# Gated three-branch attention block with cross-attention, RMS norm and feed-forward network

A Trainium2 kernel in Tile, and a series of changes to it. Each change is traced through the code, then its result is given.

The kernel projects the inputs, spills rows to DRAM, runs cross-attention, the attention of branch a and the attention of branch b in turn, then mixes the gated branches, applies `w_out`, normalizes and runs the feed-forward network. Products with weights split each fp32 operand into a high and a low F32R part and add three matmuls per term; `halves`, `quad` and `rights` arrange blocks so that a 2x2 product needs fewer block products. The tensor engine writes PSUM banks, the scalar and vector engines evacuate them, and gate work is interleaved with attention through `some_blocks`. Tile orders engines and DMAs by the tiles they touch, and each pool tag hands its few slots from one tile to the next when the earlier tile's last access is done. In the second attention part `strict[0]` holds the tensor engine to program order.

## The inputs

The reference program's inputs, by name, type and shape:

~~~text
x: float32 [1, 1024, 1024]
mem: float32 [1, 256, 1024]
norm_mix: float32 [1, 1024]
w_in: float32 [1, 1024, 6656]
w_gate: float32 [1, 1024, 3072]
b_gate: float32 [1, 3072]
a_q_norm: float32 [1, 64]
a_k_norm: float32 [1, 64]
a_lambda_q1: float32 [1, 64]
a_lambda_k1: float32 [1, 64]
a_lambda_q2: float32 [1, 64]
a_lambda_k2: float32 [1, 64]
a_subln: float32 [1, 128]
b_q_norm: float32 [1, 128]
b_k_norm: float32 [1, 128]
mem_norm: float32 [1, 1024]
w_mem_kv: float32 [1, 1024, 1024]
c_q_norm: float32 [1, 128]
c_k_norm: float32 [1, 128]
w_branch: float32 [1, 3, 512, 1024]
w_out: float32 [1, 1024, 1024]
norm_ffn: float32 [1, 1024]
w_ffn_gate: float32 [1, 1024, 2816]
w_ffn_up: float32 [1, 1024, 2816]
w_ffn_down: float32 [1, 2816, 1024]
~~~

## The kernel

This version passes the check below. Parts that the changes do not touch are left out, as marked.

~~~python
import math
from functools import partial
from contextlib import ExitStack
import concourse.bass as bass
import concourse.tile as tile
from concourse import mybir
from concourse.masks import make_identity
from concourse._compat import with_exitstack
F32 = mybir.dt.float32
F32R = mybir.dt.float32r
F16 = mybir.dt.float16
I32 = mybir.dt.int32
AF = mybir.ActivationFunctionType
ALU = mybir.AluOpType
AX = mybir.AxisListType
PSUM = bass.MemoryType.PSUM
DRAM = bass.MemoryType.DRAM
P = 128
D = 1024
T = 1024
KT = D // P
NMEM = 256
AH = 4
BH = 4
DFF = 2816
NF = DFF // P
EPS = 1e-6
LAMBDA_INIT = 0.8 - 0.6
BIG = 1e30
A4 = 16
EV_BUFS = {"g": 5, "s": 4, "c": 2, "ws": 2}
EARLY = 3
NG = 12
C_FIRST, C_STEP, A_FIRST, A_STEP, B_FIRST, B_STEP = 2, 0.375, 18, 1.0, 52, 1.64
C_LAG, A_LAG, B_LAG, END_LAG = 1, 0, 8, 2
A_AHEAD = (0, 1, 1, 1, 1, 1, 0, 0)
JOBS_AHEAD = 2
X_ADD = "10011000 00000000"
X_LOW = "00110001 11101110"
KV_LOW = "1110 0000 0111 1011"
T_LOW = "1101 0101 0101 0101"
GATE_ADD = "11011"
T_ORDER = (("T1", (0, 1, 2, 3)), ("T3", (0, 1, 2)), ("T4", (0, 1, 2, 3)), ("T3", (3,)))
SLOPE_A = [2.0 ** (-8.0 * (i + 1) / AH) for i in range(AH)]
SLOPE_B = [2.0 ** (-8.0 * (i + 1) / 12) for i in range(12)]
UNITS = ([(h, 4 + h) for h in range(4)] + [(8, 9), (10, 11)] + [(12 + n, 24 + n) for n in range(12)]
         + [(36 + h, 40 + h) for h in range(4)] + [(44, 45), (46, 47)])
U_AQK, U_AV, U_BQK, U_BV = 0, 4, 6, 18
PK_NMIX, PK_NMEM, PK_NFFN, PK_BG = 0, 8, 16, 24
PK_AQ, PK_AK, PK_SUB, PK_BQ, PK_BK, PK_CQ, PK_CK = range(48, 55)
PK_LAM = 56
PK_COLS = PK_LAM + 4 * 64
@with_exitstack
def hybrid_block_kernel(ctx: ExitStack, tc: tile.TileContext, xT, memT, w_ab, w_cq, w_kv,
                        w_gate, w_br, w_out, w_fg, w_fu, w_fd, pk_d, strip_d, bias0_d, bias1_d, bias2_d, out):
    nc = tc.nc
    def pool(name, bufs=1, space=None, stack=ctx):
        kw = {} if space is None else {"space": space}
        if space is not DRAM:
            kw["reuse_waits"] = "tile"
        return stack.enter_context(tc.tile_pool(name=name, bufs=bufs, **kw))
    def rsqrt(tp, val, n, shape, names, bufs=None):
        z, t = (tp.tile(shape, F32, name=m, bufs=bufs) for m in names)
        nc.scalar.activation(t, val, AF.Ln, bias=cst[:, {64: 0, 128: 1, D: 3, 0: 4}[n]:][:, :1])
        nc.scalar.activation(z, t, AF.Exp, bias=cst[:, 2:3], scale=-0.5)
        nc.vector.tensor_mul(t, z, z)
        nc.vector.scalar_tensor_tensor(out=t, in0=val, scalar=n * EPS, in1=t, op0=ALU.add, op1=ALU.mult)
        nc.vector.scalar_tensor_tensor(out=z, in0=t, scalar=1.5, in1=z, op0=ALU.subtract, op1=ALU.mult, reverse0=True)
        return z
    nc.scalar.preload_act_table_set("natural_log_exp_and_others")
    dram = pool("dram", space=DRAM)
    V, G = nc.vector, nc.gpsimd
    spill = [dram.tile([P, 4, T], F32, name=f"spill{b}") for b in range(3)]
    const = pool("const")
    ident = const.tile([P, P], F32, name="ident")
    make_identity(nc, ident)
    pk = const.tile([P, PK_COLS], F32, name="pk")
    nc.sync.dma_start(out=pk, in_=pk_d)
    cst = const.tile([P, 5], F32, name="cst")
    for i, v in enumerate((64 * EPS, 128 * EPS, -0.5 * math.log(2.0), D * EPS, 0.0)):
        nc.vector.memset(cst[:, i:i + 1], v)
    ones = const.tile([P, P], F32, name="ones")
    nc.vector.memset(ones, 1.0)
    gk = const.tile([P, 8], F32, name="gk")
# ... lines 85 to 91 left out
    gx, gf = (const.tile([P, KT], F32, name=f"g{m}") for m in "xf")
    for g, col in ((gx, PK_NMIX), (gf, PK_NFFN)):
        nc.vector.tensor_scalar(out=g, in0=pk[:, col:col + KT], scalar1=(2.0 * D) ** 0.5, scalar2=None, op0=ALU.mult)
    lams = const.tile([P, 4], F32, name="lams")
# ... lines 96 to 99 left out
    def load_pieces(src, nk, cols, engs=((nc.scalar.copy, nc.gpsimd),), then=None):
        kp = 512 // cols
        pieces = []
        for k0 in range(0, nk, 2 * kp):
            kn = min(2 * kp, nk - k0)
            raw = wp.tile([P, 1024], F32, name="raw", bufs=3)[:, :kn * cols]
            dma = nc.sync.dma_start(out=raw.rearrange("p (a b) -> p a b", b=cols), in_=src[:, k0:k0 + kn])
            if then:
                in_turn(dma)
                then.pop()()
            for k1 in range(0, kn, kp):
                w = min(kp, kn - k1) * cols
                r = raw[:, k1 * cols:k1 * cols + w]
                wh = wp.tile([P, 512], F32R, name="wh", bufs=8)[:, :w]
                wl = wp.tile([P, 512], F32R, name="wl", bufs=8)[:, :w]
                hi, lo = engs[len(pieces) % len(engs)]
                hi(wh, r)
                lo.tensor_sub(wl, r, wh.bitcast(F32))
                pieces.append((wh, wl))
        def at(k):
            i = (k % kp) * cols
            return [t[:, i:i + cols] for t in pieces[k // kp]]
        return at
    big = pool("big", 16)
    hT = [[big.tile([P, 2, 512], F32R, name="t4") for _ in range(KT)] for _ in range(2)]
    att = ctx.enter_context(ExitStack())
    banks = ExitStack()
    def bank_pools():
        return pool("spp", 3, PSUM, banks), pool("tpp", 2, PSUM, banks), pool("opp", 1, PSUM, banks)
    spp, tpp, opp = bank_pools()
    small = pool("small", 3, stack=att)
    def ps_tile(pl, name):
        return pl.tile([P, 512], F32, name=name)
# ... lines 133 to 144 left out
    def pe(ins):
        return in_turn(ins) if strict[0] else ins
    def matmul(out_, l, r, start=True, stop=True):
        return pe(nc.tensor.matmul(out_, lhsT=l, rhs=r, start=start, stop=stop))
    def transpose(out_, in_):
        return pe(nc.tensor.transpose(out=out_, in_=in_, identity=ident))
    def accumulate(ps, w, r, start, stop):
        (wh, wl), (rh, rl) = w, r
        matmul(ps, wh, rh, start, False)
        matmul(ps, wh, rl, False, False)
        matmul(ps, wl, rh, False, stop)
    def product(ps, w, nk, rhs):
        for k in range(nk):
            accumulate(ps, w(k), rhs(k), k == 0, k == nk - 1)
        return ps
    low = [G]
    def half_products(bank, src, rs, nk):
        n = nk * P
        ps = bank()
        wh = wp.tile([P, 512], F32R, name="wh", bufs=8)[:, :n]
        wl = wp.tile([P, 512], F32R, name="wl", bufs=8)[:, :n]
# ... lines 166 to 168 left out
    def halves(srcs, i, nk):
        raw = wp.tile([P, 1024], F32, name="raw", bufs=3)[:, :2 * nk * P].rearrange("p (a b) -> p a b", a=2)
        srcs(i, raw)
        return raw[:, 0], raw[:, 1]
    def first_block(bank, srcs, rs, nk, u2, c11):
        a11, a12 = halves(srcs, 0, nk)
        nc.scalar.copy(u2, half_products(bank, a11, rs["11"], nk))
        nc.vector.tensor_add(c11, half_products(bank, a12, rs["21"], nk), u2)
    def quad(bank, srcs, rs, nk, outs, sums, u2=None):
        (a11, a12), (a21, a22) = (halves(srcs, i, nk) for i in range(2))
        def prod(src, op):
            return half_products(bank, src, rs[op], nk)
# ... lines 181 to 201 left out
    def split(dst, src, eng):
        nc.scalar.copy(dst[:, 0], src)
        eng.tensor_sub(dst[:, 1], src, dst[:, 0].bitcast(F32))
    def pieces(w):
        return lambda i, dst: nc.sync.dma_start(out=dst.rearrange("p a (k m) -> p (a k) m", m=P), in_=w[i])
    def norm_rows(nat, n, width, eng=nc.gpsimd):
        nat = nat[:, :n]
        seg = 256 // width
        ss = small.tile([P, 16], F32, name="ss")[:, :n * seg]
        for i in range(0, n, 2):
            sq = natp.tile([P, 2, 256], F32, name="sq", bufs=1)
            nc.scalar.activation(sq, nat[:, i:i + 2], AF.Square)
            nc.vector.reduce_sum(ss[:, i * seg:(i + 2) * seg], sq.rearrange("p a (s b) -> p (a s) b", b=width), axis=AX.X)
        rs = rsqrt(small, ss, width, [P, n * seg], [f"n{n * seg}{m}" for m in "zw"])
        v = nat.rearrange("p a (s b) -> p (a s) b", b=width)
        eng.tensor_mul(v, v, rs[:, :, None].broadcast_to([P, n * seg, width]))
    def rows(n):
        return natp.tile([P, 4, 256], F32, name="nat")[:, :n]
    def store(d, c, nat):
        nc.sync.dma_start(out=d[c], in_=nat)
    def load_rows(pl, d, c):
        nat = pl.tile([P, 4, 256], F32, name="nat", bufs=2)
        nc.sync.dma_start(out=nat, in_=d[c])
        return nat
    def transposes(blocks):
        tp = ps_tile(tpp, "tp")
        for i, b in enumerate(blocks):
            transpose(tp[:, i * P:(i + 1) * P], b)
        return tp
    proj = [dram.tile([2, P, 4, 256], F32, name=f"proj{u}") for u in range(len(UNITS))]
    proj_c = [dram.tile([2, P, 4, 256], F32, name=f"projc{u}") for u in range(2)]
    hopd = {(x, k): dram.tile([P, 2, 512], F32, name=f"hop{x}{k}") for x in ("T1", "T3", "T4") for k in range(4)}
    ckd, cvd = (dram.tile([P, 1024], F32, name=f"c{x}d") for x in "kv")
    vd = [dram.tile([16, 64, P], F32, name=f"vd{h}") for h in range(BH)]
    kst = att.enter_context(ExitStack())
    natp = pool("natp", 5, stack=kst)
    kvp = pool("kvp", stack=kst)
    ckT = kvp.tile([P, 4, NMEM], F32, name="ckT")
    cV = kvp.tile([P, 2, 512], F32, name="cV")
    lamp = rows(4)[:, 0, :P].rearrange("p (a d) -> p a d", a=2)
    lamv = pk[:, PK_LAM:PK_LAM + 256].rearrange("p (a b d) -> p a b d", a=2, b=2)
    nc.vector.tensor_mul(lamp, lamv[:, :, 0], lamv[:, :, 1])
    nc.vector.reduce_sum(lams[:, 0:2], lamp, axis=AX.X)
# ... lines 245 to 247 left out
    with ExitStack() as pst:
        tq = pool("tq", 12, stack=pst)
        mT = []
        for k in range(KT // 2):
            t = tq.tile([P, 2, 512], F32R, name="t4")
            mT += [t[:, :, :NMEM], t[:, :, NMEM:]]
        st = pst.enter_context(ExitStack())
        xp = pool("xp", stack=st)
        XE, XL, KVE = ([[(V, G)[int(c)] for c in w] for w in p.split()] for p in (X_ADD, X_LOW, KV_LOW))
        def gained(dst, src, col):
            g = pk[:, col:col + 1]
            nc.scalar.activation(dst[:, 0], src, AF.Copy, scale=g)
            nc.vector.scalar_tensor_tensor(out=dst[:, 1], in0=src, scalar=g, in1=dst[:, 0].bitcast(F32),
                                           op0=ALU.mult, op1=ALU.subtract)
        def load_x(c):
            xs = [xp.tile([P, 2, 512], F32, name="xn", bufs=4) if i < 2 else tq.tile([P, 2, 512], F32, name="t4")
                  for i in range(4)]
            for i, t in enumerate(xs):
                in_turn(nc.sync.dma_start(out=t, in_=xT[i * 2 * P:(i + 1) * 2 * P, c * 512:(c + 1) * 512].rearrange("(a p) t -> p a t", p=P)))
            return [xs[k // 2][:, k % 2] for k in range(KT)]
        def scaled(c, xs):
            acc = xp.tile([P, 512], F32, name="xa")
            for k, x in enumerate(xs):
                sq = xp.tile([P, 512], F32, name="xs", bufs=3) if k else acc
# ... lines 272 to 281 left out
        def load_mem(i):
            in_turn(nc.sync.dma_start(out=ms[i], in_=memT[i * 4 * P:(i + 1) * 4 * P].rearrange("(a p) t -> p a t", p=P)))
            for k in range(4 * i, 4 * i + 4):
                gained(mT[k], ms[i][:, k % 4], PK_NMEM + k)
# ... lines 286 to 312 left out
        def hop(name, pl, ks=range(4)):
            for k in ks:
                x = diffs[name][k]
                t = pl.tile([P, 2, 512], F32R, name="t4")
                split(t, x, (V, G)[int(T_LOW.split()[int(name[1]) - 1][k])])
                hops[name].append(t)
# ... lines 319 to 351 left out
        def bank1():
            turn[0] += 1
            pl, name = ((mmp, "mm"), (spp, "sp"), (spp, "sp"), (mmp, "mm"), (spp, "sp"), (opp, "op"))[turn[0] % 6]
            return ps_tile(pl, name)
        def project2(u):
            raws = []
            for i in range(4):
                pl, name = ((wp, "raw"), (lp, "rawp"))[i % 2]
                r = pl.tile([P, 1024], F32, name=name, bufs=3)
# ... lines 361 to 364 left out
            def put(src):
                ps = []
                for k in range(2):
                    wh = wp.tile([P, 512], F32R, name="wh", bufs=8)
                    wl = wp.tile([P, 512], F32R, name="wl", bufs=8)
# ... lines 370 to 386 left out
            s1, s2 = (lp.tile([P, 1024], F32, name="ws", bufs=3) for _ in range(2))
            us = [wp.tile([P, 2, 256], F32, name="eg", bufs=3) if i % 4 else lp.tile([P, 2, 256], F32, name="pu")
# ... lines 389 to 400 left out
            nc.vector.tensor_sub(s2, a12, s2)
            for j, ps in prod(w, "T2"):
                nc.vector.tensor_add(us[j.start // 2], ps, us[j.start // 2])
            c21 = rows(4)
            for j, ps in prod(put(a11), "T3"):
                nc.vector.tensor_add(c21[:, j], ps, us[j.start // 2])
            c12, c22 = rows(4), rows(4)
            for j, ps in prod(put(s1), "T1"):
                nc.vector.tensor_add(c12[:, j], ps, us[j.start // 2])
                nc.vector.tensor_add(c22[:, j], ps, c21[:, j])
# ... lines 411 to 413 left out
            yield 0, 1, c12
            for j, ps in prod(put(a22), "T4"):
                nc.vector.tensor_sub(c21[:, j], c21[:, j], ps)
            yield 1, 0, c21
        for u in (U_AV, *range(U_AQK, U_AQK + 4, 2), *range(U_BV, U_BV + 6, 2), *range(U_BQK, U_BQK + 12, 2)):
            for i, c, nat in project2(u):
                if u < U_AV:
                    norm_rows(nat, 4, 64)
                elif U_BQK <= u < U_BV:
                    norm_rows(nat, 4, 128)
                store(proj[u + i], c, nat)
                if U_BV <= u < U_BV + BH:
                    nc.sync.dma_start(out=vd[u + i - U_BV].rearrange("(n r) j e -> (r j) n e", r=2)[:, 4 * c:4 * c + 4],
                                      in_=nat[:, :, 0:P])
            if u in (U_BV, U_BV + 2, U_BV + 4):
                x = ("T1", "T3", "T4")[(u - U_BV) // 2]
                for k in range(4):
                    nc.sync.dma_start(out=hopd[x, k], in_=hops[x][k].bitcast(F32))
    kst.close()
    ast = att.enter_context(ExitStack())
    ap = pool("ap", stack=ast)
    strip = ap.tile([P, 27 * 64], F16, name="strip")
    def load_queries_keys(h):
        return [load_rows(ap, proj[U_AQK + h], c) for c in range(2)]
    gates = [dram.tile([P, T], F32, name=f"gate{n}") for n in range(3 * KT)]
    gatep = [[dram.tile([P, 512], F32, name=f"gatep{q}{i}") for i in range(2)] for q in range(NG)]
    def left(src):
        wh = wp.tile([P, 512], F32R, name="wh", bufs=8)
        wl = wp.tile([P, 512], F32R, name="wl", bufs=8)
        nc.scalar.copy(wh, src)
        nc.gpsimd.tensor_sub(wl, src, wh.bitcast(F32))
        return lambda k: [t[:, k * P:(k + 1) * P] for t in (wh, wl)]
# ... lines 446 to 452 left out
    def hop_block(w, op):
        return block(w, lambda k: [hops[op][k][:, i] for i in range(2)])
    def gate_ab(q):
        a, u = {}, []
        def prep_11():
            (a[11], a[12]), (a[21], a[22]) = (halves(pieces((w_gate[q], w_gate[q + NG])), i, 4) for i in range(2))
            gate_engs[0].tensor_add(a[21], a[21], a[22])
            gate_engs[1].tensor_sub(a[22], a[21], a[11])
            return left(a[11])
        def run_11(w):
            u.append(early_sum())
            nc.scalar.copy(u[0], (yield from hop_block(w, "11")))
        def run_21(w):
            c11 = early_sum()
            nc.vector.tensor_add(c11, (yield from hop_block(w, "21")), u[0])
            nc.sync.dma_start(out=gates[q][:, :512], in_=c11)
        def prep_t2():
            gate_engs[2].tensor_sub(a[12], a[12], a[22])
            return left(a[22])
        def run_t2(w):
            nc.vector.tensor_add(u[0], (yield from hop_block(w, "T2")), u[0])
            nc.sync.dma_start(out=gatep[q][0], in_=u[0])
        def run_22(w):
            c12 = early_sum()
            nc.vector.tensor_add(c12, (yield from hop_block(w, "22")), u[0])
            nc.sync.dma_start(out=gatep[q][1], in_=c12)
        return ((prep_11, run_11), (lambda: left(a[12]), run_21), (prep_t2, run_t2), (lambda: left(a[12]), run_22))
    def gate_cd(q):
        a, c = {}, {}
        def prep_t3():
            raw = wp.tile([P, 1024], F32, name="raw", bufs=3)
# ... lines 484 to 489 left out
        def run_t3(w):
            c[12], c[22] = early_sum(), early_sum()
            nc.sync.dma_start(out=c[12], in_=gatep[q][1])
            nc.vector.tensor_add(c["u"], (yield from hop_block(w, "T3")), c["u"])
        def prep_t1():
            gate_engs[4].tensor_add(a[21], a[21], a[22])
            return left(a[21])
# ... lines 497 to 502 left out
        def run_t4(w):
            nc.vector.tensor_sub(c["u"], c["u"], (yield from hop_block(w, "T4")))
            nc.sync.dma_start(out=gates[q + NG][:, :512], in_=c["u"])
# ... lines 506 to 508 left out
    def early_sum():
        return wp.tile([P, 512], F32, name="eg", bufs=3)
    def reload(x):
        hops[x] = [big.tile([P, 2, 512], F32R, name="t4") for _ in range(4)]
        for k in range(4):
            nc.sync.dma_start(out=hops[x][k].bitcast(F32), in_=hopd[x, k])
# ... lines 515 to 526 left out
    def blocks_in_turn(todo):
        ready = []
        def more(n):
            while len(ready) < n:
                job = next(todo, None)
                if job is None:
                    return
                got = job[0]()
                if job[1]:
                    ready.append((got, job[1]))
        while True:
            more(1 + JOBS_AHEAD)
# ... lines 539 to 546 left out
    def some_blocks(share):
        while fill and done[0] < share:
            if next(fill[0], fill) is fill:
                fill.pop(0)
            else:
                done[0] += 1
    def some_gates(share, step=None, lag=0):
        if step is not None:
            steps.append(step)
        with ExitStack() as s_:
            if len(steps) > lag:
                s_.enter_context(tc.issue_after(steps[-1 - lag].ins))
            some_blocks(4 * share)
    with ExitStack() as st:
        cp = pool("cp", stack=st)
        ckT = cp.tile([P, 4, NMEM], F32, name="ckT")
        nc.sync.dma_start(out=ckT.rearrange("p a b -> p (a b)"), in_=ckd)
        cV = cp.tile([P, 2, 512], F32, name="cV")
        nc.sync.dma_start(out=cV.rearrange("p a b -> p (a b)"), in_=cvd)
        some_gates(C_FIRST)
        nc.sync.dma_start(out=strip, in_=strip_d)
        a_nats = load_queries_keys(0)
        for u in range(2):
            qT = [cp.tile([P, T], F32, name="cqT", bufs=4) for _ in range(2)]
            for c in range(2):
                nat = load_rows(cp, proj_c[u], c)
                for hh in range(2):
                    nc.vector.tensor_copy(qT[hh][:, c * 512:(c + 1) * 512],
                                          transposes([nat[:, i, hh * P:(hh + 1) * P] for i in range(4)]))
            for hh in range(2):
                h = 2 * u + hh
                for c in range(2):
                    pT = cp.tile([P, 2, 512], F32, name="cpT", bufs=2)
                    for i in range(4):
                        sp = ps_tile(spp, "sp")[:, :NMEM]
                        n = 4 * c + i
                        last = nc.tensor.matmul(sp, lhsT=qT[hh][:, n * P:(n + 1) * P], rhs=ckT[:, h], start=True, stop=True)
                        nm = small.tile([P, 2], F32, name="cnm")
                        nc.vector.tensor_reduce(out=nm[:, 0:1], in_=sp, op=ALU.min, axis=AX.X)
                        pr = cp.tile([P, NMEM], F32, name="cpr", bufs=3)
                        nc.scalar.activation(pr, sp, AF.Exp, bias=nm[:, 0:1], scale=-1.0, accum_out=nm[:, 1:2])
                        rl = small.tile([P, 1], F32, name="crl")
# ... lines 589 to 591 left out
                        nc.scalar.copy(pT[:, :, i * P:(i + 1) * P], tp.rearrange("p (a b) -> p a b", a=2))
                    op = ps_tile(opp, "op")
                    for k in range(2):
                        nc.tensor.matmul(op, lhsT=cV[:, k, h * P:(h + 1) * P], rhs=pT[:, k], start=k == 0, stop=k == 1)
                    oc = cp.tile([P, 512], F32, name="oc", bufs=2)
# ... lines 597 to 600 left out
    with ExitStack() as st:
        aq = pool("aq", stack=st)
        spa = pool("spa", 2, PSUM, st)
        tpp = pool("tpa", 1, PSUM, st)
        opp = pool("opa", 1, PSUM, st)
        def load_values(h):
            v = ap.tile([P, 4, 256], F32, name="nat", bufs=2).rearrange("p a b -> p (a b)").rearrange("p (k e) -> p k e", k=KT)
            for r2 in range(2):
                for s0 in range(2):
                    vs = proj[U_AV + h // 2].rearrange("c p (a b) e -> p c a b e", a=2)[64 * s0:64 * s0 + 64, :, r2, :,
                                                                                      (h % 2) * P:(h % 2 + 1) * P]
                    vd_ = v[64 * r2:64 * r2 + 64].rearrange("p (b t c) e -> p c t b e", b=2, t=2)[:, :, s0]
                    for r1 in range(2):
                        nc.sync.dma_start(out=vd_[:, r1], in_=vs[:, r1])
            return v
        def split_values(v):
            vH = ap.tile([P, KT, P], F32R, name="vH")
            vL = ap.tile([P, KT, P], F32R, name="vL")
            nc.scalar.copy(vH, v)
            nc.gpsimd.tensor_sub(vL, v, vH.bitcast(F32))
            return vH, vL
        own = (slice(0, 64), slice(64, P))
        def queries_keys(h, nats):
            QS = [aq.tile([P, T], F32R, name="qs", bufs=4) for c in range(2)]
            KA = [aq.tile([P, T], F32R, name="ka", bufs=4) for c in range(2)]
            KB = [aq.tile([P, T], F32R, name="kb", bufs=4) for c in range(2)]
# ... lines 627 to 649 left out
        def scores(qk, h, n, m, lc):
            QS, KA, KB = qk
            off = (11 - (8 * (n % 2) + n // 2)) * 64
            sp = spa.tile([P, T], F32, name="sp")
# ... lines 654 to 657 left out
            tt = aq.tile([P, T], F32, name="s4", bufs=4)
            nm = small.tile([P, 1], F32, name="anm")
# ... lines 660 to 663 left out
        def difference(pr, lc):
            rl = small.tile([P, 1], F32, name="arl")
            nc.vector.reciprocal(rl, lc[:, 1:2])
            nc.vector.scalar_tensor_tensor(out=rl, in0=lc[:, 0:1], scalar=nlam, in1=rl, op0=ALU.mult, op1=ALU.mult)
            nc.vector.scalar_tensor_tensor(out=pr[0], in0=pr[1], scalar=rl, in1=pr[0], op0=ALU.mult, op1=ALU.add)
        def turned(pr, pts, e):
            tp = spa.tile([P, T], F32, name="sp")
            for k in range(KT):
                transpose(tp[:, k * P:(k + 1) * P], pr[0][:, k * P:(k + 1) * P])
            tv = tp.rearrange("p (a b) -> p a b", a=KT)
            hi, lo = (t[:, :, e * P:(e + 1) * P] for t in pts)
            nc.scalar.copy(hi, tv)
            nc.vector.tensor_sub(lo, tv, hi.bitcast(F32))
        def outputs(h, pair, pts, lcs, v):
            vH, vL = v
            op = ps_tile(opp, "op")[:, :256]
            for k in range(8):
                if k == 4:
                    yield
                vh, vl = vH[:, k], vL[:, k]
                ph_, pl_ = (t[:, k] for t in pts)
                matmul(op, vh, ph_, k == 0, False)
                matmul(op, vh, pl_, False, False)
                matmul(op, vl, ph_, False, k == 7)
            u_ = ap.tile([P, 256], F32, name="au")
            sq = ap.tile([P, 256], F32, name="asq")
            nc.scalar.copy(u_, op)
            nc.scalar.activation(sq, op, AF.Square)
            yield
            ms_ = ps_tile(opp, "op")[:, :2]
            for e in range(2):
                matmul(ms_[:, e:e + 1], sq[:, e * P:(e + 1) * P], ones[:, :1])
            vs_ = small.tile([P, 2], F32, name="avs")
            nc.vector.scalar_tensor_tensor(out=vs_, in0=lcs[:, :, 0], scalar=P * EPS, in1=lcs[:, :, 0], op0=ALU.mult, op1=ALU.mult)
            nc.vector.tensor_add(vs_, ms_, vs_)
            y = rsqrt(small, vs_, 0, [P, 2], ("az", "aw"))
            yield
            yb = ps_tile(opp, "op")[:, :256]
            for e in range(2):
                transpose(yb[:, e * P:(e + 1) * P], y[:, e:e + 1].broadcast_to([P, P]))
            nc.vector.scalar_tensor_tensor(out=u_, in0=u_, scalar=gk[:, 3:4], in1=yb, op0=ALU.mult, op1=ALU.mult)
            nc.sync.dma_start(out=spill[0][:, h, pair * 256:(pair + 1) * 256], in_=u_)
            yield
        def blocks(n):
            some_blocks(done[0] + n)
        strict[0] = True
        blocks(8)
        for part in queries_keys(0, a_nats):
            blocks(5)
            qk = part
        v = load_values(0)
        vs_of = {0: split_values(v)}
        todo = [(h, n) for h in range(AH) for n in range(KT)]
        exps, sums_of, behind, qks = {}, {}, iter(()), {0: qk}
        def score(i, m):
            if i < len(todo):
                h, n = todo[i]
                if i % 2 == 0 and m == 0:
                    sums_of[i // 2] = small.tile([P, 2, 2], F32, name="alc", bufs=4)
                tt, last = scores(qks[h], h, n, m, sums_of[i // 2][:, i % 2])
                exps[i, m] = tt
                if m:
                    steps.append(last)
        score(0, 0)
        score(0, 1)
        some_blocks(4 * A_FIRST)
        for i, (h, n) in enumerate(todo):
            if n == 0 and h < AH - 1:
                ahead = queries_keys(h + 1, load_queries_keys(h + 1))
            if i % 2 == 0:
                pts = [aq.tile([P, KT, 256], F32R, name=f"pt{x}") for x in "HL"]
            pr = [exps.pop((i, m)) for m in range(2)]
            difference(pr, sums_of[i // 2][:, i % 2])
            score(i + 1, 0)
            blocks(2 if n % 2 else 1)
            if n % 2 == 0:
                next(behind, None)
            score(i + 1, 1)
            if n % 2 == 0:
                next(behind, None)
            else:
                blocks(1)
            turned(pr, pts, n % 2)
            if h < AH - 1:
                for _ in range(A_AHEAD[n]):
                    qks[h + 1] = next(ahead)
                if n == 6:
                    v = load_values(h + 1)
            next(behind, None)
            if n % 2:
                behind = outputs(h, n // 2, pts, sums_of.pop(i // 2), vs_of[h])
            elif n == 0 and h:
                vs_of[h] = split_values(v)
            blocks(2)
        for k in (2, 2, 3, 1):
            blocks(k)
            next(behind)
        strict[0] = False
    ast.close()
    spp, tpp, opp = bank_pools()
    with ExitStack() as st:
        up = pool("up", stack=st)
        bp = pool("bp", stack=st)
        bias0 = bp.tile([P, 256], F32, name="bias0")
        bias1 = bp.tile([P, 512], F32, name="bias1")
        bias2 = bp.tile([P, 128], F32, name="bias2")
        for t, s in ((bias0, bias0_d), (bias1, bias1_d), (bias2, bias2_d)):
            nc.sync.dma_start(out=t, in_=s)
        biases = (bias0, bias1, bias2)
        mix, oT = [], {}
        def fetch_out(b):
            for k in range(4):
                for c in range(2):
                    oT[b, k, c] = big.tile([P, 2, 512], F32R, name="t4")
                    t = bp.tile([P, 512], F32, name="oa", bufs=2)
                    nc.sync.dma_start(out=t, in_=spill[b][:, k, c * 512:(c + 1) * 512])
                    split(oT[b, k, c], t, nc.gpsimd)
        def branch_a():
            yield lambda: fetch_out(0), None
            def run(d, c):
                def products_(w):
                    if c == 0:
                        mix.append(big.tile([P, 2, 512], F32, name="t4"))
                    nc.scalar.copy(mix[d][:, c], (yield from block(w, lambda k: [oT[0, k, c][:, i] for i in range(2)])))
                return products_
            for d in range(KT):
                ws = []
                def prep(d=d, ws=ws):
                    ws.append(load_pieces(w_br[d], 4, P))
                    return ws[0]
                yield prep, run(d, 0)
# ... lines 795 to 798 left out
        def operands(h, g):
            slope = SLOPE_B[4 * g + h]
            bw = (256, 512, 128)[g]
            bias = bp.tile([P, 512], F32, name="bias", bufs=2)[:, :bw]
            nc.gpsimd.tensor_scalar(out=bias, in0=biases[g], scalar1=slope, scalar2=None, op0=ALU.mult)
            qT = bp.tile([P, T], F32, name="bqT", bufs=2)
            kT = bp.tile([P, T], F32, name="bkT", bufs=2)
# ... lines 806 to 816 left out
            if g == 0:
                vt = bp.tile([P, 9, P], F32, name="vc", bufs=2)
# ... lines 819 to 822 left out
            else:
                vt = bp.tile([P, KT, P], F32, name="bvt", bufs=2)
# ... lines 825 to 830 left out
        for h in range(BH):
            st_mc = bp.tile([P, 3, 2, 8], F32, name="mc", bufs=2)
            U = []
            for g in range(3):
# ... lines 835 to 837 left out
                u_ = up.tile([P, T], F32, name=f"u{g}", bufs=2)
                U.append(u_)
                nms, ls = st_mc[:, g, 0], st_mc[:, g, 1]
                if g == 0:
                    kv_ = kT.rearrange("p (r j) -> p r j", r=16)
                    b0 = bias.rearrange("p (r j) -> p r j", r=16)
                    for q4 in range(2):
                        op = ps_tile(opp, "op")
                        for i in range(4):
# ... lines 847 to 852 left out
                            tt = bp.tile([P, 256], F32, name="bt", bufs=3)[:, :16 * w]
# ... lines 854 to 856 left out
                            pr = bp.tile([P, 256], F32, name="bpr", bufs=3)
                            t3 = tt.rearrange("p (r j) -> p r j", r=16)
                            tp = ps_tile(tpp, "tp")
                            pT = bp.tile([P, 4, P], F32, name="bpT", bufs=3)
# ... lines 861 to 865 left out
                            else:
                                l2 = small.tile([P, 2], F32, name="bl2")
# ... lines 868 to 890 left out
                elif g == 1:
                    for q4 in range(2):
                        op = ps_tile(opp, "op")
                        for r2 in range(2):
                            r = 2 * q4 + r2
                            tp = ps_tile(tpp, "tp")
                            pT = bp.tile([P, 4, P], F32, name="bpT", bufs=3)
                            for hi in range(2):
# ... lines 899 to 902 left out
                                tt = bp.tile([P, 256], F32, name="bt", bufs=3)
# ... lines 904 to 906 left out
                                pr = bp.tile([P, 256], F32, name="bpr", bufs=3)
# ... lines 908 to 917 left out
                else:
                    for q4 in range(2):
                        op = ps_tile(opp, "op")
                        tp = ps_tile(tpp, "tp")
                        pT = bp.tile([P, 4, P], F32, name="bpT", bufs=3)
# ... lines 923 to 928 left out
                        for i in range(4):
                            n = 4 * q4 + i
                            ii = slice(i * P, (i + 1) * P)
                            tt = bp.tile([P, 256], F32, name="bt", bufs=3)[:, :P]
# ... lines 933 to 935 left out
                            pr = bp.tile([P, 256], F32, name="bpr", bufs=3)[:, :P]
# ... lines 937 to 946 left out
            mr = bp.tile([48, P], F32, name="mr", bufs=1)
            nc.vector.tensor_copy(mr, tp)
            md = dram.tile([3, 2, T], F32, name="md", bufs=2)
# ... lines 950 to 953 left out
            mm_ = bp.tile([P, 3, 2, 8], F32, name="mm_", bufs=1)
            nc.sync.dma_start(out=mm_, in_=md.rearrange("g q (p i) -> p g q i", i=8))
            mn = bp.tile([P, 2, 8], F32, name="mn", bufs=1)
            nc.vector.tensor_tensor(out=mn[:, 0], in0=mm_[:, 0, 0], in1=mm_[:, 1, 0], op=ALU.min)
            nc.vector.tensor_tensor(out=mn[:, 0], in0=mn[:, 0], in1=mm_[:, 2, 0], op=ALU.min)
            eg = bp.tile([P, 3, 8], F32, name="eg", bufs=1)
            el = bp.tile([P, 3, 8], F32, name="el", bufs=1)
# ... lines 961 to 967 left out
            wd = dram.tile([3, T], F32, name="wd", bufs=2)
            nc.sync.dma_start(out=wd.rearrange("g (p i) -> p g i", i=8), in_=eg)
            W = up.tile([P, 3, T], F32, name="W", bufs=1)
# ... lines 971 to 978 left out
    att.close()
    pb = pool("pb", 6, PSUM)
    ev = pool("ev")
    a4x = pool("a4x", 4)
    a4 = pool("a4", A4)
    turn = [0]
    def bank():
        turn[0] += 1
        return ps_tile(mmp, "mm") if turn[0] % 4 == 0 else ps_tile(pb, "pb")
    def t4(pl, dt=F32R):
        return pl.tile([P, 2, 512], dt, name="t4")
    def t2(name):
        return ev.tile([P, 512], F32, name=name, bufs=EV_BUFS[name])
    CS = [slice(c * 512, (c + 1) * 512) for c in range(2)]
    def right(pl, src, eng):
        t = t4(pl)
        split(t, src, eng)
        return t
    def rights(blocks, pls, gain, scale):
        rs, t2s = {}, []
        n = len(blocks)
        def make(name, srcs):
            rs[name] = [right(pls[name][i], x, V) for i, x in enumerate(srcs)]
        for i, ((b11, b12), (b21, b22)) in enumerate(blocks):
            for b, g in ((b12, i), (b22, i + n)):
                V.scalar_tensor_tensor(out=b, in0=b, scalar=gain[:, g:g + 1], in1=scale, op0=ALU.mult, op1=ALU.mult)
            V.tensor_sub(b11, b12, b11)
            t2s.append(t2("s"))
            V.tensor_sub(t2s[-1], b22, b11)
            rs.setdefault("T2", []).append(right(pls["T2"][i], t2s[-1], V))
        for (b11, b12), (b21, b22) in blocks:
            V.tensor_sub(b12, b22, b12)
        make("T3", [b[0][1] for b in blocks])
        for i, ((b11, b12), (b21, b22)) in enumerate(blocks):
            V.tensor_sub(b21, t2s[i], b21)
        make("T4", [b[1][0] for b in blocks])
        make("T1", [b[0][0] for b in blocks])
        make("22", [b[1][1] for b in blocks])
        return rs
    def outs(*tags):
        return [partial(t2, tag) for tag in tags]
    sums, = outs("ws")
    G_OUTS, S_OUTS = outs(*"gggg"), outs(*"ssss")
    def blocks_of(ts_):
        return [[[t[:, c] for c in range(2)] for t in p_] for p_ in ts_]
    def gate_of(n, c):
        g = t2("g")
        nc.sync.dma_start(out=g, in_=gates[n][:, CS[c]])
        nc.scalar.activation(g, g, AF.Sigmoid, bias=pk[:, PK_BG + n:PK_BG + n + 1])
        return g
    x1 = mix
    x1d = dram.tile([KT, P, T], F32, name="x1d")
    def branch(b, d, c, wb):
        return product(bank(), wb, 4, lambda k: (oT[b, k, c][:, 0], oT[b, k, c][:, 1]))
    def gated(b, d, c, wb):
        g = gate_of(b * KT + d, c)
        V.tensor_mul(g, branch(b, d, c, wb), g)
        V.tensor_add(mix[d][:, c], mix[d][:, c], g)
    def whole_gate(n):
        g = t4(a4, F32)
        nc.sync.dma_start(out=g.rearrange("p a b -> p (a b)"), in_=gates[n])
        nc.scalar.activation(g, g, AF.Sigmoid, bias=pk[:, PK_BG + n:PK_BG + n + 1])
        return g
    def gated_first(d, wb):
        g0, g2 = whole_gate(d), whole_gate(2 * KT + d)
        V.tensor_mul(mix[d], mix[d], g0)
        for c in range(2):
            V.tensor_mul(g2[:, c], branch(2, d, c, wb), g2[:, c])
        V.tensor_add(mix[d], mix[d], g2)
    mh, wo, pss = {}, {}, {}
    def split_mix(d, c, pl):
        mh[d, c] = right(pl, mix[d][:, c], V)
    def load_out(d):
        raw = wp.tile([P, 1024], F32, name="raw", bufs=3)
        nc.sync.dma_start(out=raw.rearrange("p (k m) -> p k m", m=P), in_=w_out[d])
        wo[d] = [right(a4 if d < 6 else a4x, raw[:, i * 512:(i + 1) * 512], G) for i in range(2)]
    def out_block(d, c):
        xt = t2("c")
        nc.sync.dma_start(out=xt, in_=xT[d * P:(d + 1) * P, CS[c]])
        ps = bank()
        for k in range(KT):
            accumulate(ps, [wo[d][k // 4][:, i, k % 4 * P:(k % 4 + 1) * P] for i in range(2)],
                       [mh[k, c][:, i] for i in range(2)], k == 0, k == KT - 1)
        x = x1[d][:, c]
        V.tensor_add(x, ps, xt)
        nc.sync.dma_start(out=x1d[d][:, CS[c]], in_=x)
        sq = t2("s")
        nc.scalar.activation(sq, x, AF.Square)
        if c not in pss:
            pss[c] = [ps_tile(mmp, "mm"), 0]
        pss[c][1] += 1
        nc.tensor.matmul(pss[c][0], lhsT=ones, rhs=sq, start=pss[c][1] == 1, stop=pss[c][1] == KT)
    def row_scale(c):
        return rsqrt(ev, pss[c][0], D, [P, 512], ("g", "g"), EV_BUFS["g"])
    h2 = {"11": [], "21": []}
    def norm_first(k, r, rst):
        i = k + 4 * (r == "21")
        V.scalar_tensor_tensor(out=x1[i][:, 0], in0=x1[i][:, 0], scalar=gf[:, i:i + 1], in1=rst, op0=ALU.mult, op1=ALU.mult)
        h2[r].append(right(big if k % 2 else a4x if r == "11" else a4, x1[i][:, 0], V))
    for d in range(KT):
        gated_first(d, load_pieces(w_br[2 * KT + d], 4, P))
    for c in range(2):
        for k in range(4):
            o = t2("c")
            nc.sync.dma_start(out=o, in_=spill[1][:, k, CS[c]])
            oT[1, k, c] = right(a4 if c else a4x, o, G)
    for d in range(KT):
        gated(1, d, 0, load_pieces(w_br[KT + d], 4, P))
        split_mix(d, 0, big)
    for d in range(KT):
        load_out(d)
        out_block(d, 0)
        gated(1, d, 1, load_pieces(w_br[KT + d], 4, P))
    tc.keep_in_program_order(nc.scalar.preload_act_table_set("natural_log_exp_and_others"))
    for d in range(KT):
        split_mix(d, 1, a4 if d < 4 else big)
    rst = row_scale(0)
    for n, d in enumerate(reversed(range(KT))):
        out_block(d, 1)
        norm_first(n % 4, ("11", "21")[n // 4], rst)
    HF = NF // 2
    OPS = ("11", "21", "T2", "T3", "T4", "T1", "22")
    actd = {op: dram.tile([P, HF, 512], F32, name=f"act{op}") for op in OPS}
    gs, early = {}, {}
    def gate(f, i, c, blk):
        nc.scalar.activation(blk, blk, AF.Silu)
        gs[f, i, c] = blk
    def act(f, i, c, blk):
# ... lines 1107 to 1112 left out
        if i == c:
            nc.sync.dma_start(out=actd["22" if i else "11"][:, f], in_=t)
        elif i:
            nc.sync.dma_start(out=actd["21"][:, f], in_=t)
        else:
            right_sums(f)
    def right_sums(f):
# ... lines 1120 to 1127 left out
        V.tensor_sub(t4_, t2_, b21)
        for op, t in (("T1", t1), ("T3", b12), ("T2", t2_), ("T4", t4_)):
            nc.sync.dma_start(out=actd[op][:, f], in_=t)
    ups = {}
    stages = ((w_fg, G_OUTS, gate), (w_fu, S_OUTS, act))
    def ahead(f):
        for w, to, then in stages:
            u2, c11 = t2("g") if 2 * f + (w is w_fu) < 3 else early_sum(), t2("c")
            first_block(partial(ps_tile, pb, "pb"), pieces((w[f],)), h2, 4, u2, c11)
            early[f, then] = u2
            then(f, 0, 0, c11)
    rst = row_scale(1)
    for f in range(EARLY):
        low[0] = V if f else G
        ahead(f)
    bl = blocks_of([(x1[k], x1[k + 4]) for k in range(4)])
    h2 |= rights(bl, {**{x: [a4] * 4 for x in ("T2", "T3", "T4")}, "T1": [a4x] * 2 + [a4] * 2, "22": [big] * 4}, gf, rst)
    wd, groups = {}, [range(k, min(k + 2, HF)) for k in range(0, HF, 2)]
    def load_down(i, j, pls):
        for g, pl in zip(groups, pls):
            t = t4(pl, F32)[:, :len(g)]
            nc.sync.dma_start(out=t, in_=w_fd[i][:, j * HF + g[0]:j * HF + g[0] + len(g)])
            for k in g:
                wd[i, j, k] = t[:, k - g[0]]
    for f in range(HF):
        for w, to, then in stages:
            low[0] = V if f == 0 and w is w_fg else G
            for b in quad(bank, pieces((w[f], w[f + HF])), h2, 4, to, sums, early.get((f, then))):
                then(f, *b)
        if f == 0:
            load_down(0, 0, [big] * 6)
    def down(op, left):
        ps = [bank() for _ in range(4)]
        for g in groups:
            raw = wp.tile([P, 1024], F32, name="raw", bufs=3).rearrange("p (a b) -> p a b", a=2)[:, :len(g)]
            nc.sync.dma_start(out=raw, in_=actd[op][:, g[0]:g[0] + len(g)])
            for k in g:
                r = right(a4, raw[:, k - g[0]], V)
                src = left(k)
                wh = wp.tile([P, 512], F32R, name="wh", bufs=8)
                wl = wp.tile([P, 512], F32R, name="wl", bufs=8)
# ... lines 1169 to 1187 left out
    def s1_of(k):
        V.tensor_add(wd[1, 0, k], wd[1, 0, k], wd[1, 1, k])
        return wd[1, 0, k]
# ... lines 1191 to 1218 left out
_INS = ["xT", "memT", "w_ab", "w_cq", "w_kv", "w_gate", "w_br", "w_out", "w_fg", "w_fu", "w_fd",
        "pk", "strip", "bias0", "bias1", "bias2"]
def _layout(inputs):
# ... lines 1222 to 1224 left out
    def tok(v):
        return v.reshape(64, 4, 4, -1).transpose(2, 1, 0, 3).reshape(T, -1)
    a["xT"] = tok(i["x"][0]).T
    a["memT"] = i["mem"][0].T
    def kblocks(w, cols):
        k, n = w.shape
        return w.reshape(k // P, P, n // cols, cols).transpose(2, 1, 0, 3)
    w = kblocks(i["w_in"][0], P)
    def pairs(ps):
        return np.stack([np.concatenate([w[c] for c in u], axis=-1) for u in ps])
# ... lines 1235 to 1243 left out
    def cols(v):
        return v.reshape(-1, P).T
    lam = np.concatenate([i[n][0] for n in ("a_lambda_q1", "a_lambda_k1", "a_lambda_q2", "a_lambda_k2")])
    a["pk"] = np.concatenate([
        cols(i["norm_mix"][0]), cols(i["mem_norm"][0]), cols(i["norm_ffn"][0]), cols(i["b_gate"][0]),
        np.tile(i["a_q_norm"][0], 2)[:, None], np.tile(i["a_k_norm"][0], 2)[:, None], cols(i["a_subln"][0]),
# ... lines 1250 to 1255 left out
    def masked(dist, ok):
        return np.where(ok, dist, BIG).astype(np.float32)
# ... lines 1258 to 1268 left out
def kernel(**inputs):
# ... lines 1270 to 1273 left out
    args = [nc.dram_tensor(f"in_{n}", v.shape, mybir.dt.from_np(v.dtype), kind="ExternalInput").ap()
            for n, v in arrays.items()]
    args.append(nc.dram_tensor("out_0", (D, T), F32, kind="ExternalOutput").ap())
# ... lines 1277 to 1282 left out
~~~

## The check

Each version is built for the chip and then run in the instruction-level simulator with its race detector on. The run must end, and the outputs must be finite and agree with the reference within bounds. A version can fail by a data race (a PSUM bank conflict among them), a semaphore race, a deadlock, NaN or inf, wrong values, a read of memory that it has not written, or a refusal by the build. The simulator fills memory that was never written with NaN and refuses most reads of bytes that still belong to an earlier tile. Tile gives a tile its slot at its first write; tiles of one tag take their slots in the order in which the code first writes them, while other ready work may be reordered; a deadlock over slots is found when the kernel is built.

## Change 1, to the kernel above

~~~diff
--- before.py
+++ after.py
@@ -1074,7 +1074,7 @@
     def norm_first(k, r, rst):
         i = k + 4 * (r == "21")
         V.scalar_tensor_tensor(out=x1[i][:, 0], in0=x1[i][:, 0], scalar=gf[:, i:i + 1], in1=rst, op0=ALU.mult, op1=ALU.mult)
-        h2[r].append(right(big if k % 2 else a4x if r == "11" else a4, x1[i][:, 0], V))
+        h2[r].append(right(big if k % 2 else a4x, x1[i][:, 0], V))
     for d in range(KT):
         gated_first(d, load_pieces(w_br[2 * KT + d], 4, P))
     for c in range(2):
@@ -1141,7 +1141,7 @@
         low[0] = V if f else G
         ahead(f)
     bl = blocks_of([(x1[k], x1[k + 4]) for k in range(4)])
-    h2 |= rights(bl, {**{x: [a4] * 4 for x in ("T2", "T3", "T4")}, "T1": [a4x] * 2 + [a4] * 2, "22": [big] * 4}, gf, rst)
+    h2 |= rights(bl, {**{x: [a4] * 4 for x in ("T2", "T1", "T3", "T4")}, "22": [big] * 4}, gf, rst)
     wd, groups = {}, [range(k, min(k + 2, HF)) for k in range(0, HF, 2)]
     def load_down(i, j, pls):
         for g, pl in zip(groups, pls):
~~~

The even-numbered h2["21"] tiles move from a4 to a4x, and the T1 tiles, formerly split between the two pools, all move to a4. Two things are to be checked: whether a4x's four slots can serve all four even-k h2 tiles once the wo tiles leave them, and whether a4's sixteen slots can hold T2, T3, T4 and T1 together.

a4x has four slots. After the four oT[1, k, 0] tiles, last read in the `gated(1, d, 0, ...)` loop, it holds two wo tiles each for d = 6 and d = 7. The last loop runs `out_block(d, 1)` for d = 7 first and d = 6 second, and these are the last reads of the four. The even-k h2 tiles are written at n = 0, 2, 4 and 6, each after its own `out_block`. Two slots are back before the n = 0 write and all four before n = 2, so four tiles meet four slots.

In a4, twelve slots hold wo[0] to wo[5] and four hold mh[0, 1] to mh[3, 1]. `out_block(d, 1)` for d = 5 down to 0 makes their last reads, and no h2 tile sits in a4. `rights` then writes T2, T3, T4 and T1, four each: 16 tiles in 16 slots. "22" takes the four big slots that mh[4, 1] to mh[7, 1] leave. The next printed a4 writer, `right(a4, ...)` in `down`, splits rows loaded from `actd`, which the feed-forward loop has filled, so none of these tiles waits for it.

Verdict: it passes the check.

Result: the version passed the check.

## Change 2, to the kernel above

~~~diff
--- before.py
+++ after.py
@@ -698,7 +698,7 @@
             nc.vector.tensor_add(vs_, ms_, vs_)
             y = rsqrt(small, vs_, 0, [P, 2], ("az", "aw"))
             yield
-            yb = ps_tile(opp, "op")[:, :256]
+            yb = ps_tile(tpp, "tp")[:, :256]
             for e in range(2):
                 transpose(yb[:, e * P:(e + 1) * P], y[:, e:e + 1].broadcast_to([P, P]))
             nc.vector.scalar_tensor_tensor(out=u_, in0=u_, scalar=gk[:, 3:4], in1=yb, op0=ALU.mult, op1=ALU.mult)
~~~

The tile yb, which receives the broadcast transposes of y in outputs, moves from opp to tpp. Two things are to be checked: whether tpp's single slot passes between yb and the other transposes under the strict PE order without a circular wait, and whether u_ keeps its contents until its multiply and its store to spill[0] finish, with the next pair's op free to start earlier.

`tpp` is here `pool("tpa", 1, PSUM, st)`: one slot, shared by yb and the transposes of `queries_keys`; `turned` uses `spa`. In odd iterations `qks[h + 1] = next(ahead)` stands before the fourth `next(behind, None)`, and first writes and PE order follow that sequence. yb's two transposes read y, finished in the third step. Its only reader multiplies by u_ and `gk`, both written earlier, so the slot returns without any later PE instruction. In the other direction `queries_keys` is handed rows loaded from `proj`, and its "qs", "ka" and "kb" tags have four slots for two tiles per head. Neither side needs the other's later tile.

u_ is the single "au" slot: `nc.scalar.copy(u_, op)`, the in-place multiply, then the DMA to `spill[0]`. For every pair but the last, steps one to three run in an even iteration and step four in the next odd one, before `behind = outputs(...)`. The next pair's copy therefore follows all three accesses and waits for the store. In `opp` the order is op, ms_, next op; ms_ leaves with `nc.vector.tensor_add(vs_, ms_, vs_)`, so the next op may start in its own bank while yb is unread.

Verdict: it passes the check.

Result: the version passed the check.

## Change 3, on top of change 2

~~~diff
--- before.py
+++ after.py
@@ -234,10 +234,10 @@
     ckd, cvd = (dram.tile([P, 1024], F32, name=f"c{x}d") for x in "kv")
     vd = [dram.tile([16, 64, P], F32, name=f"vd{h}") for h in range(BH)]
     kst = att.enter_context(ExitStack())
-    natp = pool("natp", 5, stack=kst)
     kvp = pool("kvp", stack=kst)
     ckT = kvp.tile([P, 4, NMEM], F32, name="ckT")
     cV = kvp.tile([P, 2, 512], F32, name="cV")
+    natp = pool("natp", 5, stack=kst)
     lamp = rows(4)[:, 0, :P].rearrange("p (a d) -> p a d", a=2)
     lamv = pk[:, PK_LAM:PK_LAM + 256].rearrange("p (a b d) -> p a b d", a=2, b=2)
     nc.vector.tensor_mul(lamp, lamv[:, :, 0], lamv[:, :, 1])
@@ -420,7 +420,7 @@
                 if u < U_AV:
                     norm_rows(nat, 4, 64)
                 elif U_BQK <= u < U_BV:
-                    norm_rows(nat, 4, 128)
+                    norm_rows(nat, 4, 128, V if u == U_BQK + 10 else G)
                 store(proj[u + i], c, nat)
                 if U_BV <= u < U_BV + BH:
                     nc.sync.dma_start(out=vd[u + i - U_BV].rearrange("(n r) j e -> (r j) n e", r=2)[:, 4 * c:4 * c + 4],
@@ -432,6 +432,7 @@
     kst.close()
     ast = att.enter_context(ExitStack())
     ap = pool("ap", stack=ast)
+    c_nats = [load_rows(ap, proj_c[0], c) for c in range(2)]
     strip = ap.tile([P, 27 * 64], F16, name="strip")
     def load_queries_keys(h):
         return [load_rows(ap, proj[U_AQK + h], c) for c in range(2)]
@@ -564,15 +565,17 @@
         cV = cp.tile([P, 2, 512], F32, name="cV")
         nc.sync.dma_start(out=cV.rearrange("p a b -> p (a b)"), in_=cvd)
         some_gates(C_FIRST)
-        nc.sync.dma_start(out=strip, in_=strip_d)
-        a_nats = load_queries_keys(0)
         for u in range(2):
             qT = [cp.tile([P, T], F32, name="cqT", bufs=4) for _ in range(2)]
             for c in range(2):
-                nat = load_rows(cp, proj_c[u], c)
                 for hh in range(2):
                     nc.vector.tensor_copy(qT[hh][:, c * 512:(c + 1) * 512],
-                                          transposes([nat[:, i, hh * P:(hh + 1) * P] for i in range(4)]))
+                                          transposes([c_nats[c][:, i, hh * P:(hh + 1) * P] for i in range(4)]))
+            if u == 0:
+                c_nats = [load_rows(ap, proj_c[1], c) for c in range(2)]
+                nc.sync.dma_start(out=strip, in_=strip_d)
+            else:
+                a_nats = load_queries_keys(0)
             for hh in range(2):
                 h = 2 * u + hh
                 for c in range(2):
@@ -690,7 +693,7 @@
             nc.scalar.copy(u_, op)
             nc.scalar.activation(sq, op, AF.Square)
             yield
-            ms_ = ps_tile(opp, "op")[:, :2]
+            ms_ = ps_tile(tpp, "tp")[:, :2]
             for e in range(2):
                 matmul(ms_[:, e:e + 1], sq[:, e * P:(e + 1) * P], ones[:, :1])
             vs_ = small.tile([P, 2], F32, name="avs")
@@ -714,7 +717,7 @@
         v = load_values(0)
         vs_of = {0: split_values(v)}
         todo = [(h, n) for h in range(AH) for n in range(KT)]
-        exps, sums_of, behind, qks = {}, {}, iter(()), {0: qk}
+        exps, sums_of, behind, before, qks = {}, {}, iter(()), iter(()), {0: qk}
         def score(i, m):
             if i < len(todo):
                 h, n = todo[i]
@@ -735,29 +738,30 @@
             pr = [exps.pop((i, m)) for m in range(2)]
             difference(pr, sums_of[i // 2][:, i % 2])
             score(i + 1, 0)
-            blocks(2 if n % 2 else 1)
-            if n % 2 == 0:
-                next(behind, None)
+            blocks(2)
+            next(behind, None)
             score(i + 1, 1)
             if n % 2 == 0:
                 next(behind, None)
-            else:
-                blocks(1)
             turned(pr, pts, n % 2)
+            if n % 2 == 0:
+                next(before, None)
+                before = behind
             if h < AH - 1:
                 for _ in range(A_AHEAD[n]):
                     qks[h + 1] = next(ahead)
                 if n == 6:
                     v = load_values(h + 1)
-            next(behind, None)
             if n % 2:
                 behind = outputs(h, n // 2, pts, sums_of.pop(i // 2), vs_of[h])
             elif n == 0 and h:
                 vs_of[h] = split_values(v)
             blocks(2)
-        for k in (2, 2, 3, 1):
+        for k in (2, 2, 3, 0):
             blocks(k)
-            next(behind)
+            if k == 3:
+                next(before)
+                blocks(1)
         strict[0] = False
     ast.close()
     spp, tpp, opp = bank_pools()
~~~

Cross-attention rows are prefetched as c_nats, ms_ joins yb in tpp, each pair's last outputs step is deferred through before, and the closing loop is rewritten. Two things are to be checked: whether the single au slot is freed by the earlier pair's last step in time for the next u_, and whether every outputs generator is advanced through its store into spill[0].

"au" has one slot. In an even iteration the two `next(behind, None)` calls trace the newer pair's `nc.scalar.copy(u_, op)` before `next(before, None)` traces the older pair's multiply and store. The copy must wait for that store. The store needs yb, which in the version it starts from lies in `tpp`; the slot there is left by the older ms_ at `nc.vector.tensor_add(vs_, ms_, vs_)`. yb's transposes read y and need nothing from the newer u_, so the slot is handed on.

The generator of a pair needs four `next` calls to reach its DMA. Pair 2 of head 3 gets two at n == 6, its third at n == 7, and its fourth from `next(before)` when k == 3. At n == 7 `behind = outputs(...)` then creates pair 3. The closing loop over `(2, 2, 3, 0)` calls `blocks(k)`, one `blocks(1)` and that single `next(before)`; no line advances `behind`. A generator that is never advanced executes no statement, so pair 3 issues no matmul and no store.

`spill[0][:, 3, 768:1024]` is never written. `fetch_out(0)` loads columns 512:1024 at k = 3, c = 1, and 256 of those 512 columns are the simulator's NaN.

Verdict: it produces NaN or inf.

Result: the version produced NaN or inf.

~~~text
NonfiniteError: spill0_58 has 32768 nan elements, 50%
~~~

## Change 4, to the kernel above

~~~diff
--- before.py
+++ after.py
@@ -420,7 +420,7 @@
                 if u < U_AV:
                     norm_rows(nat, 4, 64)
                 elif U_BQK <= u < U_BV:
-                    norm_rows(nat, 4, 128)
+                    norm_rows(nat, 4, 128, V if u == U_BQK + 10 else G)
                 store(proj[u + i], c, nat)
                 if U_BV <= u < U_BV + BH:
                     nc.sync.dma_start(out=vd[u + i - U_BV].rearrange("(n r) j e -> (r j) n e", r=2)[:, 4 * c:4 * c + 4],
@@ -432,6 +432,7 @@
     kst.close()
     ast = att.enter_context(ExitStack())
     ap = pool("ap", stack=ast)
+    c_nats = [load_rows(ap, proj_c[0], c) for c in range(2)]
     strip = ap.tile([P, 27 * 64], F16, name="strip")
     def load_queries_keys(h):
         return [load_rows(ap, proj[U_AQK + h], c) for c in range(2)]
~~~

The last U_BQK pair's norm_rows multiply moves to the vector engine, and two proj_c[0] row tiles are loaded into ap as c_nats, which no other line shown uses. Two things are to be checked: whether the in-place multiply on nat stays ordered between the statistics and store, and whether ap's two nat slots are released from c_nats so that a_nats can take them.

`u == U_BQK + 10` is u = 16, the last value of `range(U_BQK, U_BQK + 12, 2)`. For each such nat, `norm_rows` squares `nat[:, i:i + 2]` for i = 0 and 2, reduces into ss, forms rs by `rsqrt`, and then runs `eng.tensor_mul(v, v, ...)` over eight segments of 128. The multiply reads rs, so it follows both reductions, and it overwrites the bytes that the two Square reads used. `store` reads nat afterwards. Tile tracks these accesses on tiles, whichever engine runs them, and supplies the same-engine semaphore which the Trainium skill's VectorE page says the DRAIN does not replace. Both inputs start at partition 0, so the quadrant hazard of that page does not arise.

The two c_nats tiles fill both "nat" slots of `ap`. Each has one access, the DMA of `load_rows`; a release depends on accessors only, so it follows that DMA even though the Python list lives on. `a_nats = load_queries_keys(0)` writes the third and fourth tiles of the tag and waits just for those two DMAs. Those DMAs wait for nothing from a_nats. The tag already reserved two slots of this shape, so the pool does not grow.

Verdict: it passes the check.

Result: the version passed the check.

## Change 5, to the kernel above

~~~diff
--- before.py
+++ after.py
@@ -1081,7 +1081,7 @@
         for k in range(4):
             o = t2("c")
             nc.sync.dma_start(out=o, in_=spill[1][:, k, CS[c]])
-            oT[1, k, c] = right(a4 if c else a4x, o, G)
+            oT[1, k, c] = right(a4, o, G)
     for d in range(KT):
         gated(1, d, 0, load_pieces(w_br[KT + d], 4, P))
         split_mix(d, 0, big)
~~~

The c == 0 tiles of oT[1, k, c] move from a4x to a4, so all eight tiles of that branch come from one pool. Two things are to be checked: whether a4 gets the four c == 0 slots back in time for the twelve wo tiles it holds beside the c == 1 tiles, and whether the c == 1 slots are released before split_mix(d, 1, a4) needs them.

a4 has 16 slots. The `whole_gate` tiles end inside their own `gated_first`, so the eight oT[1, k, c] tiles then take eight. The `gated(1, d, 0, ...)` loop makes the last reads of the c == 0 tiles; it stands before the first `load_out` and reads no wo tile. wo[0] to wo[3] fill the other eight slots, and wo[4] and wo[5] take the four that the c == 0 tiles return: 4 + 12 = 16. wo[6] and wo[7] go to a4x, whose four slots are empty.

`split_mix(d, 1, a4 if d < 4 else big)` needs four a4 slots while wo[0] to wo[5] stay until `out_block(d, 1)`. They must come from the c == 1 tiles, last read by the `gated(1, d, 1, ...)` calls. In code order the last of their bank tiles follows those of `out_block(d, 0)` for d = 0 to 7, and these read wo tiles, all placed above, and mh[k, 0] in big. Nothing on that path reads an mh[d, 1], so the four slots return and mh[0, 1] to mh[3, 1] fit. mh[4, 1] to mh[7, 1] use big slots that mh[k, 0] leave after `out_block(7, 0)`.

Verdict: it passes the check.

Result: the version passed the check.

## Change 6, on top of change 4

~~~diff
--- before.py
+++ after.py
@@ -234,10 +234,10 @@
     ckd, cvd = (dram.tile([P, 1024], F32, name=f"c{x}d") for x in "kv")
     vd = [dram.tile([16, 64, P], F32, name=f"vd{h}") for h in range(BH)]
     kst = att.enter_context(ExitStack())
-    natp = pool("natp", 5, stack=kst)
     kvp = pool("kvp", stack=kst)
     ckT = kvp.tile([P, 4, NMEM], F32, name="ckT")
     cV = kvp.tile([P, 2, 512], F32, name="cV")
+    natp = pool("natp", 5, stack=kst)
     lamp = rows(4)[:, 0, :P].rearrange("p (a d) -> p a d", a=2)
     lamv = pk[:, PK_LAM:PK_LAM + 256].rearrange("p (a b d) -> p a b d", a=2, b=2)
     nc.vector.tensor_mul(lamp, lamv[:, :, 0], lamv[:, :, 1])
@@ -565,15 +565,17 @@
         cV = cp.tile([P, 2, 512], F32, name="cV")
         nc.sync.dma_start(out=cV.rearrange("p a b -> p (a b)"), in_=cvd)
         some_gates(C_FIRST)
-        nc.sync.dma_start(out=strip, in_=strip_d)
-        a_nats = load_queries_keys(0)
         for u in range(2):
             qT = [cp.tile([P, T], F32, name="cqT", bufs=4) for _ in range(2)]
             for c in range(2):
-                nat = load_rows(cp, proj_c[u], c)
                 for hh in range(2):
                     nc.vector.tensor_copy(qT[hh][:, c * 512:(c + 1) * 512],
-                                          transposes([nat[:, i, hh * P:(hh + 1) * P] for i in range(4)]))
+                                          transposes([c_nats[c][:, i, hh * P:(hh + 1) * P] for i in range(4)]))
+            if u == 0:
+                c_nats = [load_rows(ap, proj_c[1], c) for c in range(2)]
+                nc.sync.dma_start(out=strip, in_=strip_d)
+            else:
+                a_nats = load_queries_keys(0)
             for hh in range(2):
                 h = 2 * u + hh
                 for c in range(2):
@@ -691,7 +693,7 @@
             nc.scalar.copy(u_, op)
             nc.scalar.activation(sq, op, AF.Square)
             yield
-            ms_ = ps_tile(opp, "op")[:, :2]
+            ms_ = ps_tile(tpp, "tp")[:, :2]
             for e in range(2):
                 matmul(ms_[:, e:e + 1], sq[:, e * P:(e + 1) * P], ones[:, :1])
             vs_ = small.tile([P, 2], F32, name="avs")
@@ -715,7 +717,7 @@
         v = load_values(0)
         vs_of = {0: split_values(v)}
         todo = [(h, n) for h in range(AH) for n in range(KT)]
-        exps, sums_of, behind, qks = {}, {}, iter(()), {0: qk}
+        exps, sums_of, behind, before, qks = {}, {}, iter(()), iter(()), {0: qk}
         def score(i, m):
             if i < len(todo):
                 h, n = todo[i]
@@ -736,28 +738,30 @@
             pr = [exps.pop((i, m)) for m in range(2)]
             difference(pr, sums_of[i // 2][:, i % 2])
             score(i + 1, 0)
-            blocks(2 if n % 2 else 1)
-            if n % 2 == 0:
-                next(behind, None)
+            blocks(2)
+            next(behind, None)
             score(i + 1, 1)
             if n % 2 == 0:
                 next(behind, None)
-            else:
-                blocks(1)
             turned(pr, pts, n % 2)
+            if n % 2 == 0:
+                next(before, None)
+                before = behind
             if h < AH - 1:
                 for _ in range(A_AHEAD[n]):
                     qks[h + 1] = next(ahead)
                 if n == 6:
                     v = load_values(h + 1)
-            next(behind, None)
             if n % 2:
                 behind = outputs(h, n // 2, pts, sums_of.pop(i // 2), vs_of[h])
             elif n == 0 and h:
                 vs_of[h] = split_values(v)
             blocks(2)
-        for k in (2, 2, 3, 1):
+        for k in (2, 2, 3, 0):
             blocks(k)
+            if k == 3:
+                next(before)
+                blocks(1)
             next(behind)
         strict[0] = False
     ast.close()
~~~

Cross-attention now reads prefetched c_nats, kvp opens before natp, ms_ moves to tpp, and each pair's last outputs step is deferred through before. Two things are to be checked: whether the single au slot can be freed by before's last step without depending on work that waits for the next u_, and whether ap's two nat slots serve c_nats, a_nats and load_values in turn.

`u_ = ap.tile([P, 256], F32, name="au")` has one slot, and `opp` is `pool("opa", 1, PSUM, st)`, also one, shared by op and yb. In head 0, pair 0 is created at n == 1, takes two steps at n == 2, becomes `before`, and takes its third at n == 3, where pair 1 is created. At n == 4 pair 1 takes two steps: its op fills the `opp` slot, and `nc.scalar.copy(u_, op)` asks for "au". Only then does `next(before, None)` trace pair 0's `yb = ps_tile(opp, "op")[:, :256]`.

The circle has two slots. Pair 1's copy waits for "au", held by pair 0's u_ until its multiply and store. That multiply reads yb. yb waits for the `opp` slot, held by pair 1's op, which is free only after that copy has read it. Neither slot can move.

The "nat" slots are no cause. The transposes of c_nats for u = 0 precede the load of `proj_c[1]`, those for u = 1 precede `a_nats`, and `queries_keys(0, a_nats)` precedes `load_values(0)`. The scheduler is stuck on the two slots and the build stops.

Verdict: it deadlocks.

Result: the version deadlocked.

~~~text
DeadlockException: Deadlock detected!
Tile t4_10261 (needed by I-10265, InstDMACopy from kernel.py::515) is waiting for a slot of tag 't4' (without tag= or offset=, a tile's tag is its name) of pool 'big' (bufs=16); all of that tag's slots are held by t4_102, t4_103, t4_104, t4_105, t4_106, t4_107, t4_108, t4_109, t4_114, t4_115, t4_116, t4_117, t4_1250, t4_1253, t4_1256, t4_1259.
Tile nat_8764 (needed by I-8765, InstDMACopy from kernel.py::617) is waiting for a slot of tag 'nat' (without tag= or offset=, a tile's tag is its name) of pool 'ap' (bufs=2); all of that tag's slots are held by nat_8206, nat_8208.
[cut]
~~~

## Change 7, on top of change 1

~~~diff
--- before.py
+++ after.py
@@ -1051,7 +1051,7 @@
     def load_out(d):
         raw = wp.tile([P, 1024], F32, name="raw", bufs=3)
         nc.sync.dma_start(out=raw.rearrange("p (k m) -> p k m", m=P), in_=w_out[d])
-        wo[d] = [right(a4 if d < 6 else a4x, raw[:, i * 512:(i + 1) * 512], G) for i in range(2)]
+        wo[d] = [right(a4, raw[:, i * 512:(i + 1) * 512], G) for i in range(2)]
     def out_block(d, c):
         xt = t2("c")
         nc.sync.dma_start(out=xt, in_=xT[d * P:(d + 1) * P, CS[c]])
@@ -1074,7 +1074,7 @@
     def norm_first(k, r, rst):
         i = k + 4 * (r == "21")
         V.scalar_tensor_tensor(out=x1[i][:, 0], in0=x1[i][:, 0], scalar=gf[:, i:i + 1], in1=rst, op0=ALU.mult, op1=ALU.mult)
-        h2[r].append(right(big if k % 2 else a4x, x1[i][:, 0], V))
+        h2[r].append(right(big if k % 2 else a4, x1[i][:, 0], V))
     for d in range(KT):
         gated_first(d, load_pieces(w_br[2 * KT + d], 4, P))
     for c in range(2):
@@ -1091,7 +1091,7 @@
         gated(1, d, 1, load_pieces(w_br[KT + d], 4, P))
     tc.keep_in_program_order(nc.scalar.preload_act_table_set("natural_log_exp_and_others"))
     for d in range(KT):
-        split_mix(d, 1, a4 if d < 4 else big)
+        split_mix(d, 1, a4x if d < 4 else big)
     rst = row_scale(0)
     for n, d in enumerate(reversed(range(KT))):
         out_block(d, 1)
@@ -1141,7 +1141,7 @@
         low[0] = V if f else G
         ahead(f)
     bl = blocks_of([(x1[k], x1[k + 4]) for k in range(4)])
-    h2 |= rights(bl, {**{x: [a4] * 4 for x in ("T2", "T1", "T3", "T4")}, "22": [big] * 4}, gf, rst)
+    h2 |= rights(bl, {**{x: [a4] * 4 for x in ("T2", "T3", "T4")}, "T1": [a4x] * 4, "22": [big] * 4}, gf, rst)
     wd, groups = {}, [range(k, min(k + 2, HF)) for k in range(0, HF, 2)]
     def load_down(i, j, pls):
         for g, pl in zip(groups, pls):
~~~

All wo tiles go to a4, the first four split_mix(d, 1) tiles and T1 to a4x, and the even-numbered h2 tiles to a4. Two things are to be checked: whether a4x's four slots return from the mh tiles before T1 is written, and whether a4's sixteen slots suffice for the wo tiles while the oT[1, k, 1] tiles are still being read.

a4x's four slots serve the oT[1, k, 0] tiles, then mh[0, 1] to mh[3, 1], whose last reader is `out_block(0, 1)`, then the four T1 tiles, which `rights` writes after that loop. That chain closes no circle by itself.

a4 has 16 slots. The four oT[1, k, 1] tiles and the twelve tiles of wo[0] to wo[5] fill them, so `load_out(6)` waits. wo[0] to wo[5] are held until `out_block(d, 1)`, which reads every mh[k, 1]; mh[6, 1] is split from `mix[6][:, 1]` after `gated(1, 6, 1, ...)`. That same call still has to read the oT[1, k, 1] tiles. All 16 slots thus wait for it.

Its product needs a bank. `bank()` has counted 16 calls in `gated_first` and 8 in the c = 0 loop, then two per d: `out_block(6, 0)` is turn 37 and `gated(1, 6, 1, ...)` turn 38. Neither is a multiple of 4, so both are "pb" tiles, and tiles of one tag are first written in code order. Turn 38 must follow turn 37, whose first matmul reads wo[6], which waits for an a4 slot. The circle is closed.

Verdict: it deadlocks.

Result: the version deadlocked.

~~~text
DeadlockException: Deadlock detected!
Tile t4_14762 (needed by I-14763, InstTensorCopy from kernel.py::203) is waiting for a slot of tag 't4' (without tag= or offset=, a tile's tag is its name) of pool 'a4' (bufs=16); all of that tag's slots are held by t4_14141, t4_14146, t4_14151, t4_14156, t4_14377, t4_14380, t4_14442, t4_14445, t4_14506, t4_14509, t4_14570, t4_14573, t4_14634, t4_14637, t4_14698, t4_14701.
Tile t4_14901 (needed by I-14902, InstTensorCopy from kernel.py::203) is waiting for a slot of tag 't4' (without tag= or offset=, a tile's tag is its name) of pool 'big' (bufs=16); all of that tag's slots are held by t4_13231, t4_13346, t4_13425, t4_13529, t4_13596, t4_13631, t4_13666, t4_13735, t4_14183, t4_14210, t4_14237, t4_14264, t4_14291, t4_14318, t4_14345, t4_14372.
[cut]
~~~
